# Later first-pair R2 rope projection through PSUM bank 7, with matching reorders on the PE, Scalar and Vector engines, plus load and gating order tweaks

A Trainium2 kernel in raw Bass, reviewed for correctness before it was run.

## The reference

~~~python
import math
import jax
import jax.numpy as jnp
from jax import lax
import numpy as np
D_MODEL = 1024
BATCH = 1
SEQ = 1024
DEPTH = 2
DEC_BATCH = 8
DEC_SEQ = 16
PAST_LEN = 1024
CHUNK = 64
N_A = DEPTH // 2
N_B = DEPTH - N_A
HGRN_EXPAND = 128
A_WIDTH = D_MODEL
A_HEADS = A_WIDTH // HGRN_EXPAND
A_DK = HGRN_EXPAND
A_DV = A_WIDTH // A_HEADS
B_HEADS = 16
Q_LORA = 512
KV_LORA = 256
NOPE_DIM = 128
ROPE_DIM = 64
B_DV = 128
B_WIDTH = B_HEADS * B_DV
Q_BLOCK = 128
ROPE_BASE = 10000.0
EPS = 1e-6
NEG_INF = -1e30
ATTN_SCALE = (NOPE_DIM + ROPE_DIM) ** -0.5
ALPHA = (2 * DEPTH) ** 0.25
BETA = (8 * DEPTH) ** -0.25
kernel_name = 'hybrid_hgrn2_mla_yoco_stream_step'
def rms_norm(x, g):
    xf = x.astype(jnp.float32)
    y = xf * lax.rsqrt(jnp.mean(xf * xf, axis=-1, keepdims=True) + EPS)
    return (y * g.astype(jnp.float32)).astype(x.dtype)
def layer_norm(x, g, b):
    xf = x.astype(jnp.float32)
    mu = jnp.mean(xf, axis=-1, keepdims=True)
    var = jnp.mean(jnp.square(xf - mu), axis=-1, keepdims=True)
    y = (xf - mu) * lax.rsqrt(var + EPS) * g.astype(jnp.float32) + b.astype(jnp.float32)
    return y.astype(x.dtype)
def rope(x, pos):
    half = ROPE_DIM // 2
    inv = jnp.power(ROPE_BASE, -jnp.arange(half, dtype=jnp.float32) / half)
    ang = pos.astype(jnp.float32)[:, None] * inv[None, :]
    ang = ang.reshape((ang.shape[0],) + (1,) * (x.ndim - 3) + (half,))
    cos, sin = jnp.cos(ang), jnp.sin(ang)
    xf = x.astype(jnp.float32)
    x1, x2 = xf[..., :half], xf[..., half:]
    return jnp.concatenate([x1 * cos - x2 * sin, x1 * sin + x2 * cos], axis=-1).astype(x.dtype)
def gla_chunked(q, k, v, log_f, s0, chunk):
    bsz, t, h, dk = q.shape
    dv = v.shape[-1]
    n = t // chunk
    f32 = jnp.float32
    q, k, log_f = [a.astype(f32).reshape(bsz, n, chunk, h, dk) for a in (q, k, log_f)]
    v = v.astype(f32).reshape(bsz, n, chunk, h, dv)
    b = jnp.cumsum(log_f, axis=2)
    mid = chunk // 2
    b_mid = b[:, :, mid:mid + 1]
    q_in = q * jnp.exp(b - b_mid)
    k_in = k * jnp.exp(b_mid - b)
    causal = jnp.tril(jnp.ones((chunk, chunk), dtype=bool))
    scores = jnp.einsum('bnlhk,bnshk->bnhls', q_in, k_in)
    scores = jnp.where(causal, scores, 0.0)
    o_intra = jnp.einsum('bnhls,bnshv->bnlhv', scores, v)
    b_last = b[:, :, -1]
    chunk_state = jnp.einsum('bnshk,bnshv->bnhkv', k * jnp.exp(b_last[:, :, None] - b), v)
    decay = jnp.exp(b_last)
    def step(s, inp):
        d, cs = inp
        return d[..., None] * s + cs, s
    s_final, s_prev = lax.scan(step, s0.astype(f32),
                               (jnp.moveaxis(decay, 1, 0), jnp.moveaxis(chunk_state, 1, 0)))
    s_prev = jnp.moveaxis(s_prev, 0, 1)
    o_inter = jnp.einsum('bnlhk,bnhkv->bnlhv', q * jnp.exp(b), s_prev)
    o = (o_intra + o_inter).reshape(bsz, t, h, dv)
    return o, s_final
def mixer_hgrn2(x, w_in, lb, norm_g, w_out, s0, chunk):
    bsz, t, _ = x.shape
    proj = jnp.einsum('btd,de->bte', x, w_in)
    qa, za, ia, ga = jnp.split(proj, 4, axis=-1)
    shp = (bsz, t, A_HEADS, A_DK)
    lbh = lb.reshape(A_HEADS, A_DK)
    zf = za.astype(jnp.float32).reshape(shp)
    log_f = jnp.log(lbh + (1.0 - lbh) * jax.nn.sigmoid(zf))
    k = (1.0 - lbh) * jax.nn.sigmoid(-zf)
    o, s = gla_chunked(qa.reshape(shp), k, ia.reshape(bsz, t, A_HEADS, A_DV), log_f, s0, chunk)
    o = rms_norm(o, norm_g).reshape(bsz, t, A_WIDTH).astype(x.dtype) * jax.nn.silu(ga)
    return jnp.einsum('bte,ed->btd', o, w_out), s
def shared_latent_kv(x, pos, w_dkv, kv_norm_g):
    kv = jnp.einsum('btd,de->bte', x, w_dkv)
    c = rms_norm(kv[..., :KV_LORA], kv_norm_g)
    kr = rope(kv[..., KV_LORA:], pos)
    return c, kr
def mla_queries(x, pos, w_in, q_norm_g, w_uq, w_uk):
    bsz, t, _ = x.shape
    proj = jnp.einsum('btd,de->bte', x, w_in)
    cq = rms_norm(proj[..., :Q_LORA], q_norm_g)
    gate = proj[..., Q_LORA:]
    q = jnp.einsum('btr,re->bte', cq, w_uq).reshape(bsz, t, B_HEADS, NOPE_DIM + ROPE_DIM)
    q_lat = jnp.einsum('bthn,khn->bthk', q[..., :NOPE_DIM], w_uk)
    q_rope = rope(q[..., NOPE_DIM:], pos)
    return q_lat, q_rope, gate
def latent_attend(q_lat, q_rope, c, kr, w_uv, mask):
    s = (jnp.einsum('bqhk,bsk->bhqs', q_lat, c)
         + jnp.einsum('bqhr,bsr->bhqs', q_rope, kr)).astype(jnp.float32) * ATTN_SCALE
    if mask is not None:
        s = jnp.where(mask, s, NEG_INF)
    p = jax.nn.softmax(s, axis=-1).astype(c.dtype)
    o_lat = jnp.einsum('bhqs,bsk->bqhk', p, c)
    return jnp.einsum('bqhk,khv->bqhv', o_lat, w_uv)
def attend_prompt(q_lat, q_rope, c, kr, w_uv):
    bsz, t = q_lat.shape[:2]
    nb = t // Q_BLOCK
    key_chunk = jnp.arange(t, dtype=jnp.int32) // CHUNK
    def blk(args):
        ql, qr, start = args
        q_chunk = (start + jnp.arange(Q_BLOCK, dtype=jnp.int32)) // CHUNK
        mask = key_chunk[None, :] <= q_chunk[:, None]
        return latent_attend(ql, qr, c, kr, w_uv, mask[None, None])
    to_blocks = lambda a: jnp.moveaxis(a.reshape((bsz, nb, Q_BLOCK) + a.shape[2:]), 1, 0)
    o = lax.map(blk, (to_blocks(q_lat), to_blocks(q_rope), jnp.arange(nb, dtype=jnp.int32) * Q_BLOCK))
    return jnp.moveaxis(o, 0, 1).reshape(bsz, t, B_WIDTH)
def trunk(x, pos, s0, c_past, kr_past, chunk, p):
    bsz, t, _ = x.shape
    lb_all = jnp.cumsum(jax.nn.softmax(p['lb_gamma'].astype(jnp.float32), axis=0), axis=0)
    states = []
    c_new, kr_new = None, None
    for l in range(DEPTH):
        if l < N_A:
            out, s = mixer_hgrn2(x, p['w_in_a'][l], lb_all[l], p['a_norm_g'][l], p['w_out_a'][l], s0[l], chunk)
            states.append(s)
        else:
            if l == N_A:
                c_new, kr_new = shared_latent_kv(x, pos, p['w_dkv'], p['kv_norm_g'])
            j = l - N_A
            q_lat, q_rope, gate = mla_queries(x, pos, p['w_in_b'][j], p['q_norm_g'][j], p['w_uq'][j], p['w_uk'])
            if c_past is None:
                o = attend_prompt(q_lat, q_rope, c_new, kr_new, p['w_uv'])
            else:
                c_all = jnp.concatenate([c_past.astype(c_new.dtype), c_new], axis=1)
                kr_all = jnp.concatenate([kr_past.astype(kr_new.dtype), kr_new], axis=1)
                o = latent_attend(q_lat, q_rope, c_all, kr_all, p['w_uv'], None).reshape(bsz, t, B_WIDTH)
            out = jnp.einsum('bte,ed->btd', o * jax.nn.silu(gate), p['w_out_b'][j])
        x = layer_norm(ALPHA * x + out, p['ln_g'][l], p['ln_b'][l])
    return x, jnp.stack(states), c_new, kr_new
def setup_inputs(seed: int = 0) -> dict:
    key = jax.random.key(seed)
    ks = jax.random.split(key, 20)
    nrm = lambda k, shp, s: jax.random.normal(k, shp, jnp.float32) * s
    return {
        'x_prompt': nrm(ks[0], (BATCH, SEQ, D_MODEL), 1.0),
        'x_sample': nrm(ks[1], (DEC_BATCH, DEC_SEQ, D_MODEL), 1.0),
        'state_hgrn': nrm(ks[2], (N_A, DEC_BATCH, A_HEADS, A_DK, A_DV), 0.5),
        'cache_ckv': nrm(ks[3], (DEC_BATCH, PAST_LEN, KV_LORA), 1.0),
        'cache_krope': nrm(ks[4], (DEC_BATCH, PAST_LEN, ROPE_DIM), 1.0),
        'w_in_a': nrm(ks[5], (N_A, D_MODEL, 4 * A_WIDTH), D_MODEL ** -0.5),
        'lb_gamma': nrm(ks[6], (N_A + 1, A_WIDTH), 0.1),
        'a_norm_g': 1.0 + nrm(ks[7], (N_A, A_DV), 0.02),
        'w_out_a': nrm(ks[8], (N_A, A_WIDTH, D_MODEL), BETA * A_WIDTH ** -0.5),
        'w_dkv': nrm(ks[9], (D_MODEL, KV_LORA + ROPE_DIM), D_MODEL ** -0.5),
        'kv_norm_g': 1.0 + nrm(ks[10], (KV_LORA,), 0.02),
        'w_uk': nrm(ks[11], (KV_LORA, B_HEADS, NOPE_DIM), KV_LORA ** -0.5),
        'w_uv': nrm(ks[12], (KV_LORA, B_HEADS, B_DV), KV_LORA ** -0.5),
        'w_in_b': nrm(ks[13], (N_B, D_MODEL, Q_LORA + B_WIDTH), D_MODEL ** -0.5),
        'q_norm_g': 1.0 + nrm(ks[14], (N_B, Q_LORA), 0.02),
        'w_uq': nrm(ks[15], (N_B, Q_LORA, B_HEADS * (NOPE_DIM + ROPE_DIM)), Q_LORA ** -0.5),
        'w_out_b': nrm(ks[16], (N_B, B_WIDTH, D_MODEL), BETA * B_WIDTH ** -0.5),
        'ln_g': 1.0 + nrm(ks[17], (DEPTH, D_MODEL), 0.02),
        'ln_b': nrm(ks[18], (DEPTH, D_MODEL), 0.02),
    }
def reference(x_prompt, x_sample, state_hgrn, cache_ckv, cache_krope,
              w_in_a, lb_gamma, a_norm_g, w_out_a, w_dkv, kv_norm_g, w_uk, w_uv,
              w_in_b, q_norm_g, w_uq, w_out_b, ln_g, ln_b):
    p = dict(w_in_a=w_in_a, lb_gamma=lb_gamma, a_norm_g=a_norm_g, w_out_a=w_out_a,
             w_dkv=w_dkv, kv_norm_g=kv_norm_g, w_uk=w_uk, w_uv=w_uv,
             w_in_b=w_in_b, q_norm_g=q_norm_g, w_uq=w_uq, w_out_b=w_out_b,
             ln_g=ln_g, ln_b=ln_b)
    t_p = x_prompt.shape[1]
    pos_p = jnp.arange(t_p, dtype=jnp.int32)
    s0_p = jnp.zeros((N_A, x_prompt.shape[0], A_HEADS, A_DK, A_DV), jnp.float32)
    y_prompt, state_hgrn_prompt, ckv_prompt, krope_prompt = trunk(
        x_prompt, pos_p, s0_p, None, None, CHUNK, p)
    t_s = x_sample.shape[1]
    past = cache_ckv.shape[1]
    pos_s = past + jnp.arange(t_s, dtype=jnp.int32)
    y_sample, state_hgrn_sample, ckv_sample, krope_sample = trunk(
        x_sample, pos_s, state_hgrn, cache_ckv, cache_krope, t_s, p)
    return (y_prompt, y_sample, state_hgrn_prompt, ckv_prompt, krope_prompt,
            state_hgrn_sample, ckv_sample, krope_sample)
_drawn_inputs = setup_inputs
def setup_inputs(seed=0):
    import zlib
    import numpy as np
    out = dict(_drawn_inputs(seed))
    spreads = {}
    factors = {'cache_ckv': 5.324,
     'cache_krope': 8.0,
     'a_norm_g': 8.0,
     'kv_norm_g': 2.73,
     'w_uk': 3.165,
     'q_norm_g': 8.0,
     'w_uq': 2.881}
    for name, (base, spread) in spreads.items():
        noise = np.random.default_rng([zlib.crc32(name.encode()), seed]).standard_normal(out[name].shape)
        drawn = base * np.exp(spread * noise) if base else spread * noise
        out[name] = jnp.asarray(drawn.astype(out[name].dtype))
    for name, factor in factors.items():
        out[name] = (out[name] * factor).astype(out[name].dtype)
    return out
~~~

## The kernel before

This version passed the check below.

Parts that the change does not touch are left out, as marked.

~~~python
from contextlib import ExitStack
import numpy as np
import concourse.bass as bass
from concourse import mybir
F32 = mybir.dt.float32
F32R = mybir.dt.float32r
I32 = mybir.dt.int32
ACT = mybir.ActivationFunctionType
ALU = mybir.AluOpType
AX = mybir.AxisListType
P = 128
D = 1024
KD = D // P
SEQ, NSEQ, SLEN, PAST = 1024, 8, 16, 1024
T = SEQ + NSEQ * SLEN
NT = T // P
NPB = SEQ // P
TG = 384
NTG = T // TG
CH = 64
NCH = SEQ // CH
AH = 8
HEADS, QL, KVL, RD, NOPE, DV = 16, 512, 256, 64, 128, 128
QD = NOPE + RD
EPS = 1e-6
ALPHA = 4 ** 0.25
SCALE = QD ** -0.5
MASKED = -1e30
BANK = 512
def flat(ap):
    return ap.rearrange("p a b -> p (a b)")
def shape_constants():
# ... lines 33 to 36 left out
    c["mask_prompt"] = np.tile((s <= l).astype(np.int32), (1, 4))
# ... lines 38 to 43 left out
    pos = np.concatenate([np.arange(SEQ), np.tile(PAST + np.arange(SLEN), NSEQ)]).astype(f)
# ... lines 45 to 50 left out
    c["cos_t"] = np.tile(cos.T, (4, 1))
    c["sin_t"] = np.concatenate([-sin.T, sin.T] * 2, 0)
    return c
class Core:
# ... lines 55 to 57 left out
    def clear(self):
# ... lines 59 to 66 left out
        for s in reversed(self.sems):
            self.nc.release_semaphore(s)
    def sb(self, name, shape, dt=F32):
        if self.arena:
            return self.arena.take(name, shape, dt)
        return self.ctx.enter_context(self.nc.sbuf_tensor(name, [P] + list(shape), dt))
    def sem(self, name):
        self.sems.append(self.nc.alloc_semaphore(name))
        return self.sems[-1]
    def kept_sem(self, name):
        return self.nc.alloc_semaphore(name)
# ... lines 78 to 86 left out
GLA_STEPS = ["V0", "V1", "K0", "C0", "S0", "SI", "O0", "K1", "C1", "S1", "O1", "OT0",
# ... lines 88 to 101 left out
FEW = 2816
STAGE = 4 * 2 * QD + 4 * 2 * P
EARLY = 6
# ... lines 105 to 137 left out
BESIDE_STEPS = {1: [(0, 1)], 3: [(0, 0)], 5: [(1, 1), (1, 0)], 7: [(2, 1), (2, 0)], 9: [(3, 1), (3, 0)],
                11: [(4, 1), (4, 0)], 13: [(5, 1), (5, 0)], 15: [(6, 1), (6, 0)],
                16: [(0, 2), (1, 2), (2, 2), (3, 2), (4, 2), (5, 2), (6, 2), (7, 0), (7, 1), (7, 2)]}
WARM = 8
OUT_PARTS = [(0, slice(0, EARLY), slice(0, 2)), (0, slice(EARLY, EARLY + 1), slice(0, 2)), (2, slice(0, EARLY + 1), slice(0, 1)),
             (0, slice(KD - 1, KD), slice(0, 2)), (2, slice(KD - 1, KD), slice(0, 2)), (2, slice(0, EARLY + 1), slice(1, 2))]
PARTS_OF = {0: [0, 1, 3], 1: [0, 1, 3], 2: [2, 2, 4]}
def parts_for(i, t):
    return PARTS_OF[t][0 if i < EARLY else 1 if i == EARLY else 2] + 1
def phase_mixer_a(nc, k, x_all):
    d = k.d
    w_in = d["w_in_a"][0].rearrange("(a p) e -> p a e", p=P)
    COLUMN = [D, 0, 2 * D, 3 * D]
    with ExitStack() as ctx:
# ... lines 152 to 336 left out
        def _(pe):
# ... lines 338 to 341 left out
            def step(i, h):
# ... lines 343 to 349 left out
                def out(slot, n=1):
                    return gb[:, bank, slot * P:(slot + n) * P]
                if s in ("V0", "V1"):
                    pe.wait_ge(v_out, h)
                    for j in range(4):
# ... lines 355 to 417 left out
            XG = 2 * TG // P
# ... lines 419 to 626 left out
        def _(dve):
# ... lines 628 to 663 left out
            def body(h, proj, gla):
                def bank(s):
                    return gb[:, GLA_STEPS.index(s) % 2]
                def keys(n):
                    dve.wait_ge(pe_did[f"K{n}"], h)
                    nc.vector.tensor_copy(flat(kdn[:]), bank(f"K{n}")).then_inc(out_of[f"K{n}"], 1)
                def scores(n):
                    dve.wait_ge(zeroed, 5)
                    dve.wait_ge(pe_did[f"C{n}"], h)
# ... lines 673 to 700 left out
                def normed(n):
                    w = 4 if n < 2 else 1
                    dve.wait_ge(rs_step, h * 6 + (2 * n - 4))
                    nc.vector.tensor_tensor(on[:, 0:w], osb[:, 0:w], rs[:, 0:w].rearrange("p (a o) -> p a o", o=1).broadcast_to([P, w, P]), ALU.mult).then_inc(on_ready, 1)
                def gated(s, n):
                    dve.wait_ge(pe_did[s], h)
                    w = 4 * P if n < 2 else P
# ... lines 708 to 717 left out
                if gla:
# ... lines 719 to 723 left out
                    keys(0)
                    scores(0)
                    states(0)
                    dve.wait_ge(pe_did["SI"], h)
# ... lines 728 to 743 left out
                if gla:
                    keys(1)
                    normed(0)
                    scores(1)
                    states(1)
                    if not proj:
                        low_row(4)
                    gated("OT0", 0)
                if proj:
                    dve.wait_ge(logf_done, h + 1)
# ... lines 754 to 767 left out
                if gla:
# ... lines 769 to 773 left out
                    sample_states(0)
                    gated("OT1", 1)
                    square(2)
                    if not proj:
                        low_o(2)
                    normed(2)
                    sample_states(1)
                    gated("SOT", 2)
                if not proj:
                    low_row(7)
# ... lines 784 to 823 left out
KEPT = 2 * 4 * T + 2 * 2 * SEQ + 2 * SEQ
NCOL = (QL + HEADS * DV) // P
NCQ = QL // P
KV = KVL + RD
def middle_programs(nc, k, m, kept_at, heads):
# ... lines 829 to 873 left out
    x = [Arena(nc, (sh.rest, sh.rest + 4 * D)).take("m_x0", [D]),
         Arena(nc, (sh.kvw + 4 * KD * P * 4, stage_at)).take("m_x1", [D]), behind_gain.take("m_x2", [D])]
    gain, shift = sh.gain, behind_gain.take("m_shift", [D])
    late = Arena(nc, (stage_at + STAGE * 4, acts_at), (kept_at + 4 * KEPT, kept_at + size))
    sg = late.take("m_sg", [2, T])
# ... lines 879 to 913 left out
    def columns_free(eng, i):
        if i < NCQ:
            eng.wait_ge(cq_out, i + 1)
        else:
            eng.wait_ge(gate_out, i - NCQ + 1)
    def gates_stored(eng):
        for s in gate_stored:
            eng.wait_ge(s, 16 * (HEADS // 2))
    k.gates_stored = gates_stored
    def behind_gate(j):
        t = j - 3
        return (t - 1 if 0 <= t - 1 < NPB else None), (t if 0 <= t < NT else None)
    @block.sync
    def _(sp):
        def load_columns(i):
            if i >= 2:
                sp.wait_ge(c_done, i - 1)
            sp.dma_start(c_raw[:, i % 2], w_cols[:, :, i * P:(i + 1) * P]).then_inc(c_loaded[i % 2], 16)
        def load_pair(t):
            raw, n = sh.pair_of(t)[2], 2 if t < NT - 1 else 1
            dst = raw[:].rearrange("p h a t -> p h (a t)") if n == 2 else raw[:, :, 0]
            sp.dma_start(dst, og_tiles[:, :, t * P:(t + n) * P]).then_inc(g_loaded[t // 2 % 2], 16)
        sp.dma_start(x[0][:], row("x", 0)).then_inc(x_loaded[0], 16)
        sp.dma_start(shift[:], ln_b.partition_broadcast(P)).then_inc(ln_loaded, 16)
        load_pair(4)
        sp.dma_start(x[1][:], row("x", 1)).then_inc(x_loaded[1], 16)
        sp.dma_start(x[2][:], row("x", 2)).then_inc(x_loaded[2], 16)
        load_columns(0)
        load_columns(1)
        sp.wait_ge(y_done, 4)
        load_pair(6)
        sp.wait_ge(y_done, 5)
        load_pair(8)
        sp.wait_ge(y_done, 8)
        sp.wait_ge(turned, 8)
        sp.wait_ge(stored[1], 48)
        sp.dma_start(kvw_raw[:], d["w_dkv"].rearrange("(a p) e -> p a e", p=P)).then_inc(kv_loaded, 16)
        def store_gate(j):
            sp.wait_ge(gate_out, j + 1)
            sp.dma_start(d["scratch_gate"][j], sg[:, j % 2]).then_inc(gate_stored[j % 2], 16)
        def store_kv(t):
            ckv, kr = ((d["ckv_prompt"][0, t * P:(t + 1) * P], d["krope_prompt"][0, t * P:(t + 1) * P]) if t < NPB
                       else (d["ckv_sample"].rearrange("b l e -> (b l) e"), d["krope_sample"].rearrange("b l e -> (b l) e")))
            sp.wait_ge(c_ready, t + 1)
            sp.dma_start(ckv, cn[:, t % 2]).then_inc(kv_stored[t % 2], 16)
            sp.wait_ge(kr_ready, t + 1)
            sp.dma_start(kr, krn[:, t % 2, 0]).then_inc(kv_stored[t % 2], 16)
        for i in range(NCOL):
# ... lines 962 to 1197 left out
    def _(dve):
# ... lines 1199 to 1211 left out
        def norm(t):
# ... lines 1213 to 1230 left out
            for h, c in enumerate(halves):
                dve.wait_ge(gain_done, t * 2 + 1 + h)
                nc.vector.scalar_tensor_tensor(out=xt[:, c], in0=xt[:, c], scalar=rstd[:, 0:1], in1=shift[:, c], op0=ALU.mult, op1=ALU.add).then_inc(x_ready, 1)
        norm(0)
        low_g(4)
# ... lines 1236 to 1333 left out
    block.w_loaded, block.x_loaded, block.stored = w_loaded, x_loaded, stored
    block.S = dict(wh_ready=wh_ready, wl_ready=wl_ready, first_high=first_high, first_low=first_low, gh_ready=gh_ready, gl_ready=gl_ready,
                   y_done=y_done, sum_done=sum_done, stats_done=stats_done, mv_done=mv_done, rstd_step=rstd_step,
                   x_ready=x_ready, gain_done=gain_done)
    return block
PAIRS = HEADS // 2
QB = SEQ // P
GQ = 2 * P
ORDER = [(0, 0), (0, 2), (0, 1), (0, 3), (1, 0), (1, 2), (1, 1), (1, 3)]
NG = len(ORDER)
UNITS = 2 * NG
def unit(u):
    return u // 4 * 2 + u % 2, u // 2 % 2
def place_of(u):
    G, half = unit(u)
    e, g = ORDER[G]
    return e, 2 * g + half, g
TSTEPS = [(u, i, min(4, 2 * place_of(u)[2] + 2 - i)) for u in range(UNITS)
          for i in range(1 - unit(u)[1], 2 * place_of(u)[2] + 2, 4)]
PROJ = ["QA0", "QA1", "KA0", "KA1", "QA2", "R0", "R1", "R2", "UT", "V0", "V1", "V2", "V3",
        "KB0", "QB0", "KB1", "QB1", "QB2", "QL"]
NP = len(PROJ)
PLACE = {"R1": 0, "R2": 2, "V0": 3, "V1": 4, "V2": 5, "V3": 6}
FIRST_PLACE = {"R0": 6, "QA0": 5, "KA0": 2, "KA1": 3, "QA2": 4}
FIRST_PROJ = ["R0", "R1", "QA0", "QA1", "KA0", "KA1", "QA2", "R2"] + PROJ[8:]
HIGH_COUNT = {s: sum(x[0] != "R" for x in PROJ[:i + 1]) for i, s in enumerate(PROJ)}
HIGHS = HIGH_COUNT[PROJ[-1]]
STEP = {name: i for i, name in enumerate(PROJ)}
PB = 4
TB = 3
BESIDE = {0: ("KB0", 0), 1: ("QB0", 0), 2: ("KB1", 0), 3: ("QB1", 0), 4: ("QB2", 0), 6: ("QL", 0),
          9: ("QA0", 1), 10: ("QA1", 1), 11: ("KA0", 1), 12: ("KA1", 1), 13: ("QA2", 1), 14: ("R0", 1), 15: ("R1", 1)}
SPLITS = {5: (0, 1), 6: (2, 3), 7: (4, 5)}
NE = 5
KEYS_FROM = 9
NKT = 7
def step_of(s, first):
    return FIRST_PROJ.index(s) if first else STEP[s]
def place(s, first):
    return FIRST_PLACE[s] if first and s in FIRST_PLACE else PLACE.get(s, 1)
PIECES = [2 * QD] * 4 + [2 * GQ] * 2
WPARTS = len(PIECES)
def heads_programs(nc, k, m, kept_at):
    d = k.d
    block = Programs()
    ends = nc.sbuf_top + 2 * KD * T * 4
    size = 2 * KD * D * 4
    block.weights_at = weights_at = kept_at + size + FEW + 4 * KD * P * 4
# ... lines 1382 to 1384 left out
    OUK, OUV, WW = 4 * 2 * QD, 4 * 2 * QD + 2 * GQ, STAGE
# ... lines 1386 to 1399 left out
    PLACES = [max(2 * g + 2 for i, (e, g) in enumerate(ORDER) if i % 2 == slot) for slot in range(2)]
# ... lines 1401 to 1405 left out
    bank = k.bank
    names = ("uq_loaded ukv_loaded zeroed wh_ready wl_ready table_loaded proj_done proj_high proj_out rope_cos rope_moved rope_sin rope_sum rq_high rq_out s_done masked max_done "
             "exp_done inv_done scale_go p_ready t_done t_high t_out pv_done o_out ql_stored qr_stored qs_ready").split()
    S = {n: m.sem("h_" + n) for n in names}
# ... lines 1410 to 1444 left out
    def load_w(sp, pr, first):
        if not first:
            sp.wait_ge(S["wl_ready"], pr * WPARTS)
            sp.wait_ge(S["proj_done"], pr * NP + (STEP["UT"] + 1 - NP))
        for e in range(2):
            for at, col, w in ((e * NOPE, 0, NOPE), (2 * NOPE + e * RD, NOPE, RD)):
# ... lines 1451 to 1459 left out
    def _(sp):
# ... lines 1461 to 1471 left out
        def body(pr, first, last):
# ... lines 1473 to 1476 left out
            for g in range(NG):
# ... lines 1478 to 1482 left out
                if g == (1 if last else 2):
                    if last:
                        k.samples.load_first_cache(sp)
                    sp.wait_ge(S["proj_out"], pr * NP + NP)
                    sp.dma_start(d["scratch_ql"][bass.ds(pr, 1)].rearrange("o p t -> p (o t)"), flat(qlat[:])).then_inc(S["ql_stored"], 16)
                    sp.dma_start(d["scratch_qr"][bass.ds(pr, 1)].rearrange("o p t -> p (o t)"), flat(qr[0:RD])).then_inc(S["qr_stored"], 16)
# ... lines 1489 to 1498 left out
    def _(pool):
        def body(pr, first, last):
            for u in range(UNITS):
                pool.wait_ge(S["inv_done"], pr * UNITS + u + 1)
                pool.sem_inc(S["scale_go"], 1)
                nc.gpsimd.tensor_scalar(weights_of(u), weights_of(u), rsum[:, u % PB], None, ALU.mult).then_inc(S["p_ready"], 1)
                if last and u == 6:
                    pool.wait_ge(S["proj_out"], PAIRS * NP - 1)
                    k.samples.zero_loads(pool)
                if last and u == 9:
# ... lines 1509 to 1511 left out
    def _(pe):
        def W(v, a, c):
            return v(w_h)[:, a, c], v(w_l)[:, a, c]
        def proj(pr, s, first):
            i, b = step_of(s, first), place(s, first)
            earlier = [j for j in range(i) if place((FIRST_PROJ if first else PROJ)[j], first) == b]
            if s == ("R0" if first else "QA0"):
                pe.wait_ge(S["wl_ready"], pr * WPARTS + 4)
            if s == "KA0":
                pe.wait_ge(S["wl_ready"], pr * WPARTS + WPARTS)
            if earlier:
                pe.wait_ge(S["proj_out"], pr * NP + earlier[-1] + 1)
            elif first:
                k.bank_free(pe, b)
            elif b == 1:
                pe.wait_ge(S["proj_out"], pr * NP)
            elif b < 4:
                pe.wait_ge(S["exp_done"], pr * UNITS - 1 + b // 2)
            else:
                pe.wait_ge(S["t_out"], pr * len(TSTEPS))
# ... lines 1532 to 1536 left out
            elif s[0] in "QR":
                tg = int(s[-1])
                cols = slice(tg * TG, tg * TG + TG)
                for a in range(4):
                    if s[0] == "R":
                        left = W(uq, a, slice(2 * NOPE, 2 * QD))
                    else:
                        o = NOPE * (s[1] == "B")
                        left = W(uq, a, slice(o, o + NOPE))
                    mm = product(nc, bank[:, b, 0:TG], left, (k.cq_h[:, a, cols], k.cq_l[:, a, cols]), a == 0, a == 3)
            elif s == "UT":
                for j in range(4):
                    e, a = j // 2, j % 2
                    mm = nc.tensor.transpose(bank[:, b, j * P:j * P + P], uk(w_raw)[:, a, e * P:e * P + P], k.ident[:])
            elif s[0] == "K":
                o, cols = P * (s[1] == "B"), slice(BANK * int(s[2]), BANK * int(s[2]) + BANK)
                for a in range(2):
                    mm = product(nc, bank[:, b], W(uk, a, slice(o, o + P)), (k.ct_h[:, a, cols], k.ct_l[:, a, cols]), a == 0, a == 1)
            else:
                for j in range(2):
                    cols = slice((2 * int(s[1]) + j) * P, (2 * int(s[1]) + j) * P + P)
                    for a in range(2):
                        mm = product(nc, bank[:, b, j * GQ:j * GQ + GQ], (k.ct_h[:, a, cols], k.ct_l[:, a, cols]), W(uv, a, slice(0, GQ)), a == 0, a == 1)
            mm.then_inc(S["proj_done"], 1)
        def scores(pr, u):
            e, qb, g = place_of(u)
            if u < 2:
                pe.wait_ge(S["proj_out"], pr * NP + STEP[("R1", "V0")[u]] + 1)
            else:
                pe.wait_ge(S["exp_done"], pr * UNITS + u - 1)
            if u in (0, 1, 5):
                pe.wait_ge(S["rq_out"], pr * 3 + (1, 2, 3)[min(u, 2)])
            if u in (8, 9, 13):
                pe.wait_ge(S["proj_out"], pr * NP + STEP[{8: "QB0", 9: "QB1", 13: "QB2"}[u]] + 1)
            q = slice(qb * P, qb * P + P)
            n = max(GQ, P * (qb + 1))
            w = n if n <= BANK else n // 2
            for c in range(n // w):
                out, kc = bank[:, 2 * (u % 2) + c, 0:w], slice(c * w, c * w + w)
                product(nc, out, (qn_h[:, e, q], qn_l[:, e, q]), (kt_h[:, e, kc], kt_l[:, e, kc]), True, False)
                nc.tensor.matmul(out, rq[:, e, q], k.kr_l[:, kc], start=False, stop=False)
                mm = nc.tensor.matmul(out, rq[:, e, q], k.kr_h[:, kc], start=False, stop=True)
            mm.then_inc(S["s_done"], 1)
        def turn(pr, u):
            e, qb, g = place_of(u)
            pe.wait_ge(S["p_ready"], pr * UNITS + u + 1)
            for i, (uu, place, w) in enumerate(TSTEPS):
                if uu != u:
                    continue
                if i >= TB:
                    pe.wait_ge(S["t_out"], pr * len(TSTEPS) + i - TB + 1)
                else:
                    pe.wait_ge(S["proj_out"], pr * NP + STEP[("V1", "V2", "V3")[i]] + 1)
                for j in range(w):
                    key = 2 * g + 1 - (place + j)
                    mm = nc.tensor.transpose(bank[:, 4 + i % TB, j * P:j * P + P], p[:, u % PB, key * P:(key + 1) * P], k.ident[:])
                mm.then_inc(S["t_done"], 1)
        def values(pr, G, first):
            e, g = ORDER[G]
            pe.wait_ge(S["t_out"], pr * len(TSTEPS) + last_turn(G // 2 * 4 + 2 + G % 2))
            if G == 0:
                pe.wait_ge(S["proj_out"], pr * NP + STEP["V3"] + 1)
            if G == 0 and first:
                k.bank_free(pe, 7)
            else:
                pe.wait_ge(S["o_out"], pr * NG + G)
            nb = 2 * (g + 1)
            for i in range(nb):
                b, cols = nb - 1 - i, slice(e * P, e * P + P)
                mm = product(nc, value_out(G), (v_h[:, b, cols], v_l[:, b, cols]),
                             (pt_h[G % 2][:, i], pt_l[G % 2][:, i]), i == 0, i == nb - 1)
            mm.then_inc(S["pv_done"], 1)
        for s in FIRST_PROJ[:8]:
            proj(0, s, True)
        pe.wait_ge(S["zeroed"], 4)
        def body(pr, first, last):
            for s in ("UT", "V0"):
                proj(pr, s, first)
            scores(pr, 0)
            proj(pr, "V1", first)
            scores(pr, 1)
            for s in ("V2", "V3"):
                proj(pr, s, first)
            scores(pr, 2)
            for u in range(UNITS):
                if u in BESIDE and not (last and BESIDE[u][1]):
                    s, n = BESIDE[u]
                    proj(pr + n, s, first and not n)
                if last and KEYS_FROM <= u < KEYS_FROM + NKT - 1:
                    k.samples.turn_first(pe, u - KEYS_FROM)
                if u + 3 < UNITS:
                    scores(pr, u + 3)
                if u >= 4 and u % 4 < 2:
                    values(pr, u // 4 * 2 - 2 + u % 2, first)
                turn(pr, u)
            values(pr, NG - 2, first)
            if not last:
                proj(pr + 1, "R2", False)
            else:
                k.samples.turn_first(pe, NKT - 1)
            values(pr, NG - 1, first)
        pairs(pe, body)
    def split_high(act, pr, i):
        if i == 0:
            act.wait_ge(S["uq_loaded"], pr * 64 + 64)
            if not (isinstance(pr, int) and pr == 0):
                act.wait_ge(S["proj_done"], pr * NP - 1)
        if i == 4:
            act.wait_ge(S["ukv_loaded"], pr * 32 + 32)
        round_high(nc, piece(w_h, i), piece(w_raw, i)).then_inc(S["wh_ready"], 1)
    @block.scalar
    def _(act):
        def proj(pr, s, first):
            i, b = step_of(s, first), bank[:, place(s, first)]
            if s[0] == "R":
                tg = int(s[1])
# ... lines 1653 to 1660 left out
                return
            act.wait_ge(S["proj_done"], pr * NP + i + 1)
            if s == "UT":
                nc.scalar.copy(flat(ukt[:]), b).then_inc(S["proj_high"], 1)
            elif s == "QL":
# ... lines 1666 to 1676 left out
            else:
                c = int(s[1])
                round_high(nc, flat(v_h[:, 2 * c:2 * c + 2]), b).then_inc(S["proj_high"], 1)
        def shift(pr, tg, first):
            act.wait_ge(S["rope_cos"], pr * 3 + tg + 1)
            x = bank[:, place(f"R{tg}", first), 0:TG]
# ... lines 1683 to 1685 left out
        def exp(pr, u):
            act.wait_ge(S["max_done"], pr * UNITS + u + 1)
            if u in (0, 1, 3):
                act.wait_ge(S["rq_out"], pr * 3 + (1, 2, 3)[min(u, 2)])
            if u >= PB:
                act.wait_ge(S["t_done"], pr * len(TSTEPS) + last_turn(u - PB))
            nc.scalar.activation(weights_of(u), scores_of(u), ACT.Exp, bias=mx[:, u % PB], accum_out=rsum[:, u % PB]).then_inc(S["exp_done"], 1)
        def turned(pr, u):
            for i, (uu, place, w) in enumerate(TSTEPS):
                if uu != u:
                    continue
                act.wait_ge(S["t_done"], pr * len(TSTEPS) + i + 1)
                G, half = unit(u)
                if half == 0 and G >= 2 and place == 1:
                    act.wait_ge(S["pv_done"], pr * NG + G - 1)
                q = slice(half * P, half * P + P)
                round_high(nc, pt_h[G % 2][:, place:place + w, q], bank[:, 4 + i % TB, 0:w * P].rearrange("p (a q) -> p a q", a=w)).then_inc(S["t_high"], 1)
        nc.scalar.activation(qr[:, 0, 0:1], k.ident[:, 0:1], ACT.Exp)
        shift(0, 0, True)
        shift(0, 1, True)
        for s in ("QA0", "R0", "QA1", "R1", "KA0", "KA1", "QA2"):
            proj(0, s, True)
        for x in (pt_h[0], pt_h[1], pt_l[0], pt_l[1]):
            nc.scalar.activation(x[:, 0, 0:P], k.ident[:], ACT.Identity, scale=0.0).then_inc(S["zeroed"], 1)
        shift(0, 2, True)
        def body(pr, first, last):
            def beside(u):
                if u in BESIDE and BESIDE[u][0][0] != "R" and not (last and BESIDE[u][1]):
                    s, n = BESIDE[u]
                    proj(pr + n, s, first and not n)
                if last and KEYS_FROM <= u < KEYS_FROM + NKT - 1:
                    k.samples.first_keys_high(act, u - KEYS_FROM)
            for s in ("UT", "V0", "R2"):
                proj(pr, s, first)
            exp(pr, 0)
            proj(pr, "V1", first)
            exp(pr, 1)
            for s in ("V2", "V3"):
                proj(pr, s, first)
            for u in range(UNITS):
                if u % 2 == 0:
                    beside(u)
                    if u == 0:
                        exp(pr, 2)
                if u in SPLITS and not last:
                    for i in SPLITS[u]:
                        split_high(act, pr + 1, i)
                if u % 2 and u + 3 < UNITS:
                    exp(pr, u + 3)
                turned(pr, u)
                if u % 2 == 0:
                    beside(u + 1)
                    if u + 3 < UNITS:
                        exp(pr, u + 3)
                if u >= UNITS - 2 and not last:
                    shift(pr + 1, u - UNITS + 2, False)
            if not last:
                proj(pr + 1, "R0", False)
                proj(pr + 1, "R1", False)
                shift(pr + 1, 2, False)
            else:
                k.samples.first_queries_high(act)
                k.samples.first_keys_high(act, NKT - 1)
                act.wait_ge(S["s_done"], PAIRS * UNITS)
                for n in range(NCP):
                    k.samples.cache_high(act, 0, 0, n)
# ... lines 1752 to 1756 left out
    def _(dve):
        def cosines(pr, tg, first):
            dve.wait_ge(S["proj_done"], pr * NP + step_of(f"R{tg}", first) + 1)
            x = bank[:, place(f"R{tg}", first), 0:TG]
            nc.vector.tensor_tensor(rope_part(tg, 0), x, cos[:, tg * TG:tg * TG + TG], ALU.mult).then_inc(S["rope_cos"], 1)
        def sines(pr, tg):
            dve.wait_ge(S["rope_moved"], pr * 3 + tg + 1)
            dve.sem_inc(S["proj_out"], 1)
            x = rope_part(tg, 1)
            nc.vector.tensor_tensor(x, x, sin[:, tg * TG:tg * TG + TG], ALU.mult).then_inc(S["rope_sin"], 1)
# ... lines 1767 to 1778 left out
        def proj(pr, s, first):
            i, b = STEP[s], bank[:, place(s, first)]
            dve.wait_ge(S["proj_high"], pr * HIGHS + HIGH_COUNT[s])
            if s in ("UT", "QL"):
                dve.sem_inc(S["proj_out"], 1)
            elif s[0] == "Q":
                e, tg = "AB".index(s[1]), int(s[2])
                at = (slice(None), e, slice(tg * TG, tg * TG + TG))
                scaled_low(qn_l[at], b[:, 0:TG], qn_h[at]).then_inc(S["proj_out"], 1)
            elif s[0] == "K":
                e, c = "AB".index(s[1]), int(s[2])
                at = (slice(None), e, slice(c * BANK, (c + 1) * BANK))
                round_low(nc, kt_l[at], b, kt_h[at]).then_inc(S["proj_out"], 1)
            else:
                c = int(s[1])
                round_low(nc, flat(v_l[:, 2 * c:2 * c + 2]), b, flat(v_h[:, 2 * c:2 * c + 2])).then_inc(S["proj_out"], 1)
        def largest(pr, u):
            dve.wait_ge(S["s_done"], pr * UNITS + u + 1)
            n = P * (place_of(u)[1] + 1)
            b, end = (0, n) if n <= BANK else (1, n // 2)
            nc.vector.memset(bank[0:CH, 2 * (u % 2) + b, end - CH:end], MASKED).then_inc(S["masked"], 1)
            dve.wait_ge(S["masked"], pr * UNITS + u + 1)
            if u >= PB:
                dve.wait_ge(S["exp_done"], pr * UNITS + u - PB + 1)
            nc.vector.tensor_reduce(mx[:, u % PB], scores_of(u), AX.X if n <= BANK else AX.XY, ALU.max, negate=True).then_inc(S["max_done"], 1)
        def inverted(pr, u):
            dve.wait_ge(S["exp_done"], pr * UNITS + u + 1)
            nc.vector.reciprocal(rsum[:, u % PB], rsum[:, u % PB]).then_inc(S["inv_done"], 1)
        def turned(pr, u):
            for i, (uu, place, w) in enumerate(TSTEPS):
                if uu != u:
                    continue
                dve.wait_ge(S["t_high"], pr * len(TSTEPS) + i + 1)
                G, half = unit(u)
                at = (slice(None), slice(place, place + w), slice(half * P, half * P + P))
                round_low(nc, pt_l[G % 2][at], bank[:, 4 + i % TB, 0:w * P].rearrange("p (a q) -> p a q", a=w), pt_h[G % 2][at]).then_inc(S["t_out"], 1)
        def gated(pr, G, last):
            x = gate_of(G, last)
            dve.wait_ge(S["pv_done"], pr * NG + G + 1)
            if last and G >= NG - 2:
                dve.wait_ge(last_gates_loaded, 32)
            else:
                dve.wait_ge(gate_loaded[G % 2], pr * 64 + 16 * (G // 2) + 16)
            nc.vector.tensor_tensor(x, value_out(G), x, ALU.mult).then_inc(S["o_out"], 1)
        dve.wait_ge(S["table_loaded"], 32)
        cosines(0, 0, True)
        cosines(0, 1, True)
        sines(0, 0)
        sines(0, 1)
        proj(0, "QA0", True)
        rope_low(0, 0)
        proj(0, "QA1", True)
        rope_low(0, 1)
        for s in ("KA0", "KA1", "QA2"):
            proj(0, s, True)
        cosines(0, 2, True)
        sines(0, 2)
        def body(pr, first, last):
            for s in ("UT", "V0"):
                proj(pr, s, first)
            largest(pr, 0)
            proj(pr, "V1", first)
            largest(pr, 1)
            proj(pr, "V2", first)
            inverted(pr, 0)
            proj(pr, "V3", first)
            rope_low(pr, 2)
            inverted(pr, 1)
            largest(pr, 2)
            for u in range(UNITS):
                if u % 2 == 0 and 0 < u and u + 2 < UNITS:
                    inverted(pr, u + 2)
                if u in BESIDE and not (last and BESIDE[u][1]):
                    s, n = BESIDE[u]
                    if s[0] == "R":
                        cosines(pr + 1, int(s[1]), False)
                    else:
                        proj(pr + n, s, first and not n)
                if last and KEYS_FROM <= u < KEYS_FROM + NKT - 1:
                    k.samples.first_keys_low(dve, u - KEYS_FROM)
                if (u % 2 or u == 0) and u + 2 < UNITS:
                    inverted(pr, u + 2)
                if u + 3 < UNITS:
                    largest(pr, u + 3)
                if u >= 4 and u % 4 < 2:
                    gated(pr, u // 4 * 2 - 2 + u % 2, last)
                if u in SPLITS and not last:
                    for i in SPLITS[u]:
                        split_low(dve, pr + 1, i)
                if u == UNITS - 1 and not last:
                    sines(pr + 1, 0)
                    gated(pr, NG - 2, last)
                turned(pr, u)
                if u == UNITS - 1 and last:
                    gated(pr, NG - 2, last)
            if not last:
                sines(pr + 1, 1)
                cosines(pr + 1, 2, False)
                rope_low(pr + 1, 0)
                rope_low(pr + 1, 1)
                gated(pr, NG - 1, last)
                sines(pr + 1, 2)
            else:
                k.samples.first_queries_low(dve)
                k.samples.first_keys_low(dve, NKT - 1)
                for n in range(NCP - 1):
                    k.samples.cache_low(dve, 0, 0, n)
                gated(pr, NG - 1, last)
        pairs(dve, body)
    def bank_free(pe, b):
        if b == 1:
            pe.wait_ge(S["proj_out"], PAIRS * NP)
        elif b < 4:
            pe.wait_ge(S["exp_done"], PAIRS * UNITS - 1 + b // 2)
        elif b < 7:
            pe.wait_ge(S["t_out"], PAIRS * len(TSTEPS))
# ... lines 1895 to 1901 left out
KB = PAST // P
KS = PAST + SLEN
KC = 352
KPAD = 3 * KC
QS = HEADS * SLEN
TURNS = ["W1", "W4", "W2", "W3", "K0", "K1", "K2", "K3", "K4", "K5", "K6", "W0"]
BEFORE = TURNS[:4]
NCP = 3
def samples_programs(nc, k, m, kept_at, heads):
# ... lines 1911 to 1945 left out
    S = {n: m.sem("s_" + n) for n in names}
# ... lines 1947 to 2050 left out
    def _(pe):
# ... lines 2052 to 2062 left out
        def turn(x, i, par):
# ... lines 2064 to 2072 left out
            else:
                j = int(x[1])
                turn_weights(j, i if j == 0 else i - 1, n, at)
        def scores(i, par, qt, beside):
            q = slice(qt * P, qt * P + P)
            for n, c in enumerate((1, 2, 0) if qt == 0 else (0, 1, 2)):
# ... lines 2079 to 2105 left out
        def body(i, par, first, last):
# ... lines 2107 to 2117 left out
            if first:
                scores(i, par, 0, ["K0", "K1", "K2"])
                scores(i, par, 1, ["K3", "K4", "K5"])
                for x in ("K6", "W0"):
                    turn(x, i, par)
                return
            scores(i, par, 0, ["W1", "W4", "W2"])
            pe.wait_ge(S["exp_done"], i * 2)
            scores(i, par, 1, ["W3", "K0", "K1"])
            values(i - 1, 1 - par, ["K2", "K3", "K4", "K5", "K6", "W0"])
        seqs(pe, body)
# ... lines 2129 to 2368 left out
def output_programs(nc, k, m, kept_at, middle, heads, samples):
    d = k.d
    nk, first_tiles, GP, ahead, later = HEADS, 3, 4, 7, 11
    w_rows = d["w_out_b"][0].rearrange("(a p) e -> a p e", p=P)
    og_tiles = d["scratch_og"].rearrange("h p t -> p h t")
# ... lines 2374 to 2382 left out
    def split_pair(arena, name, shape, size):
# ... lines 2384 to 2386 left out
        return both[:, 0], both[:, 1], raw[:]
    w = [split_pair(first, f"o_w{i}", [D], w_bytes) for i in range(ahead)]
    g = [split_pair(second, f"o_g{i}", [GP, first_tiles, P], g_bytes) for i in range(2)]
    g += [split_pair(third, f"o_g{i}", [GP, first_tiles, P], g_bytes) for i in range(2, nk // GP)]
    w += [split_pair(third, f"o_w{i}", [D], w_bytes) for i in range(ahead, nk)]
    x = [third.take(f"o_x{i}", [D]) for i in range(2)]
    gain = third.take("o_gain", [D])
    shift = third.take("o_shift", [D])
    stats = third.take("o_stats", [2, 6])
    mv = third.take("o_mv", [2])
# ... lines 2397 to 2411 left out
    M = middle.S
# ... lines 2413 to 2421 left out
    def _(sp):
        sp.wait_ge(samples.S["s_done"], 2 * NSEQ)
        for s in heads.og_stored:
            sp.wait_ge(s, 64 * PAIRS)
        for i in range(ahead):
            if i == 0:
                load_group(sp, 0)
# ... lines 2429 to 2433 left out
        sp.wait_ge(samples.S["o_out"], NSEQ)
        for i in range(ahead, later):
            if i % GP == 0:
                load_group(sp, i // GP)
# ... lines 2438 to 2443 left out
        sp.dma_start(gain[:], d["ln_g"][1].partition_broadcast(P)).then_inc(ln_loaded, 16)
        sp.dma_start(shift[:], d["ln_b"][1].partition_broadcast(P)).then_inc(ln_loaded, 16)
        t = first_tiles
        for i in range(nk // GP):
# ... lines 2448 to 2557 left out
    def _(dve):
        def norm(t):
# ... lines 2560 to 2592 left out
            for h, c in enumerate(halves):
                dve.wait_ge(gain_done, 2 * NT + t * 2 + 1 + h)
                nc.vector.scalar_tensor_tensor(out=xt[:, c], in0=xt[:, c], scalar=rstd[:, 0:1], in1=shift[:, c], op0=ALU.mult, op1=ALU.add).then_inc(x_ready, 1)
        for i in range(nk):
            if i % GP == 0:
                group_low(dve, i // GP)
            row_low(dve, i)
            if i == ahead - 1:
                samples.gate_values(dve)
        for i in range(nk // GP):
# ... lines 2603 to 2614 left out
INPUTS = ["state_hgrn", "cache_ckv", "cache_krope", "w_in_a", "lb_gamma", "a_norm_g", "w_out_a", "w_dkv",
          "kv_norm_g", "w_uk", "w_uv", "w_in_b", "q_norm_g", "w_uq", "w_out_b", "ln_g", "ln_b"]
OUTPUTS = {"y": (NT, P, D), "state_prompt": (1, 1, AH, P, P), "ckv_prompt": (1, SEQ, KVL), "krope_prompt": (1, SEQ, RD),
           "state_sample": (1, NSEQ, AH, P, P), "ckv_sample": (NSEQ, SLEN, KVL), "krope_sample": (NSEQ, SLEN, RD)}
SCRATCH = {"scratch_o": (AH, P, T), "scratch_x": (NT, P, D), "scratch_gate": (HEADS, P, T), "scratch_og": (HEADS, P, T),
           "scratch_ql": (PAIRS, P, 4 * P), "scratch_qr": (PAIRS, RD, 2 * P)}
def encoder(nc, d):
# ... lines 2622 to 2625 left out
    def keep(stack, name, shape, side):
        return [stack.enter_context(nc.sbuf_tensor(f"{name}_{part}", [P] + shape, F32R, side=side)) for part in "hl"]
    with nc.sbuf_tensor("ident", [P, P], F32) as k.ident, nc.psum_tensor("ps", [P, 8, BANK], F32) as k.bank:
# ... lines 2629 to 2671 left out
def kernel(**inputs):
# ... lines 2673 to 2678 left out
    d = {n: nc.dram_tensor("in_" + n, list(a.shape), mybir.dt.from_np(a.dtype), kind="ExternalInput").ap() for n, a in arrays.items()}
    d.update({n: nc.dram_tensor("out_" + n, list(s), F32, kind="ExternalOutput").ap() for n, s in OUTPUTS.items()})
    d.update({n: nc.dram_tensor(n, list(s), F32, kind="Internal").ap() for n, s in SCRATCH.items()})
# ... lines 2682 to 2687 left out
~~~

## The change

The first head pair should reach its first score matmuls sooner. The third rope projection `R2` leaves the prologue, goes into the still idle bank 7, and is issued after `UT` and `V0`; its cosine, shift, sine and rounding steps then fill gaps between the first score units. `scores` for unit 1 waits only for `V0` in the first pair. In addition the middle phase fetches the tile pair it needs before the layer-norm shift, and the last pair gates group 4 ahead of `largest(15)`.

~~~diff
--- before.py
+++ after.py
@@ -933,10 +933,10 @@
             raw, n = sh.pair_of(t)[2], 2 if t < NT - 1 else 1
             dst = raw[:].rearrange("p h a t -> p h (a t)") if n == 2 else raw[:, :, 0]
             sp.dma_start(dst, og_tiles[:, :, t * P:(t + n) * P]).then_inc(g_loaded[t // 2 % 2], 16)
         sp.dma_start(x[0][:], row("x", 0)).then_inc(x_loaded[0], 16)
+        load_pair(4)
         sp.dma_start(shift[:], ln_b.partition_broadcast(P)).then_inc(ln_loaded, 16)
-        load_pair(4)
         sp.dma_start(x[1][:], row("x", 1)).then_inc(x_loaded[1], 16)
         sp.dma_start(x[2][:], row("x", 2)).then_inc(x_loaded[2], 16)
         load_columns(0)
         load_columns(1)
@@ -1353,10 +1353,10 @@
 PROJ = ["QA0", "QA1", "KA0", "KA1", "QA2", "R0", "R1", "R2", "UT", "V0", "V1", "V2", "V3",
         "KB0", "QB0", "KB1", "QB1", "QB2", "QL"]
 NP = len(PROJ)
 PLACE = {"R1": 0, "R2": 2, "V0": 3, "V1": 4, "V2": 5, "V3": 6}
-FIRST_PLACE = {"R0": 6, "QA0": 5, "KA0": 2, "KA1": 3, "QA2": 4}
-FIRST_PROJ = ["R0", "R1", "QA0", "QA1", "KA0", "KA1", "QA2", "R2"] + PROJ[8:]
+FIRST_PLACE = {"R2": 7, "R0": 6, "QA0": 5, "KA0": 2, "KA1": 3, "QA2": 4}
+FIRST_PROJ = ["R0", "R1", "QA0", "QA1", "KA0", "KA1", "QA2", "UT", "V0", "R2"] + PROJ[10:]
 HIGH_COUNT = {s: sum(x[0] != "R" for x in PROJ[:i + 1]) for i, s in enumerate(PROJ)}
 HIGHS = HIGH_COUNT[PROJ[-1]]
 STEP = {name: i for i, name in enumerate(PROJ)}
 PB = 4
@@ -1557,12 +1557,12 @@
                     cols = slice((2 * int(s[1]) + j) * P, (2 * int(s[1]) + j) * P + P)
                     for a in range(2):
                         mm = product(nc, bank[:, b, j * GQ:j * GQ + GQ], (k.ct_h[:, a, cols], k.ct_l[:, a, cols]), W(uv, a, slice(0, GQ)), a == 0, a == 1)
             mm.then_inc(S["proj_done"], 1)
-        def scores(pr, u):
+        def scores(pr, u, first=False):
             e, qb, g = place_of(u)
             if u < 2:
-                pe.wait_ge(S["proj_out"], pr * NP + STEP[("R1", "V0")[u]] + 1)
+                pe.wait_ge(S["proj_out"], pr * NP + (STEP["R1"] if u == 0 else step_of("V0", first)) + 1)
             else:
                 pe.wait_ge(S["exp_done"], pr * UNITS + u - 1)
             if u in (0, 1, 5):
                 pe.wait_ge(S["rq_out"], pr * 3 + (1, 2, 3)[min(u, 2)])
@@ -1605,17 +1605,17 @@
                 b, cols = nb - 1 - i, slice(e * P, e * P + P)
                 mm = product(nc, value_out(G), (v_h[:, b, cols], v_l[:, b, cols]),
                              (pt_h[G % 2][:, i], pt_l[G % 2][:, i]), i == 0, i == nb - 1)
             mm.then_inc(S["pv_done"], 1)
-        for s in FIRST_PROJ[:8]:
+        for s in FIRST_PROJ[:7]:
             proj(0, s, True)
         pe.wait_ge(S["zeroed"], 4)
         def body(pr, first, last):
-            for s in ("UT", "V0"):
+            for s in ("UT", "V0", "R2") if first else ("UT", "V0"):
                 proj(pr, s, first)
             scores(pr, 0)
             proj(pr, "V1", first)
-            scores(pr, 1)
+            scores(pr, 1, first)
             for s in ("V2", "V3"):
                 proj(pr, s, first)
             scores(pr, 2)
             for u in range(UNITS):
@@ -1706,22 +1706,23 @@
         for s in ("QA0", "R0", "QA1", "R1", "KA0", "KA1", "QA2"):
             proj(0, s, True)
         for x in (pt_h[0], pt_h[1], pt_l[0], pt_l[1]):
             nc.scalar.activation(x[:, 0, 0:P], k.ident[:], ACT.Identity, scale=0.0).then_inc(S["zeroed"], 1)
-        shift(0, 2, True)
         def body(pr, first, last):
             def beside(u):
                 if u in BESIDE and BESIDE[u][0][0] != "R" and not (last and BESIDE[u][1]):
                     s, n = BESIDE[u]
                     proj(pr + n, s, first and not n)
                 if last and KEYS_FROM <= u < KEYS_FROM + NKT - 1:
                     k.samples.first_keys_high(act, u - KEYS_FROM)
-            for s in ("UT", "V0", "R2"):
+            for s in ("UT", "V0") if first else ("UT", "V0", "R2"):
                 proj(pr, s, first)
             exp(pr, 0)
             proj(pr, "V1", first)
+            if first:
+                shift(pr, 2, first)
             exp(pr, 1)
-            for s in ("V2", "V3"):
+            for s in ("V2", "V3", "R2") if first else ("V2", "V3"):
                 proj(pr, s, first)
             for u in range(UNITS):
                 if u % 2 == 0:
                     beside(u)
@@ -1830,16 +1831,18 @@
         proj(0, "QA1", True)
         rope_low(0, 1)
         for s in ("KA0", "KA1", "QA2"):
             proj(0, s, True)
-        cosines(0, 2, True)
-        sines(0, 2)
         def body(pr, first, last):
             for s in ("UT", "V0"):
                 proj(pr, s, first)
+            if first:
+                cosines(pr, 2, first)
             largest(pr, 0)
             proj(pr, "V1", first)
             largest(pr, 1)
+            if first:
+                sines(pr, 2)
             proj(pr, "V2", first)
             inverted(pr, 0)
             proj(pr, "V3", first)
             rope_low(pr, 2)
@@ -1857,11 +1860,14 @@
                 if last and KEYS_FROM <= u < KEYS_FROM + NKT - 1:
                     k.samples.first_keys_low(dve, u - KEYS_FROM)
                 if (u % 2 or u == 0) and u + 2 < UNITS:
                     inverted(pr, u + 2)
+                ahead = last and u == UNITS - 4
+                if ahead:
+                    gated(pr, u // 4 * 2 - 2, last)
                 if u + 3 < UNITS:
                     largest(pr, u + 3)
-                if u >= 4 and u % 4 < 2:
+                if u >= 4 and u % 4 < 2 and not ahead:
                     gated(pr, u // 4 * 2 - 2 + u % 2, last)
                 if u in SPLITS and not last:
                     for i in SPLITS[u]:
                         split_low(dve, pr + 1, i)
~~~

## The check

The check is the build for the chip, then a run in the instruction-level simulator with its race detector on. The run must end, and the outputs must be finite and agree with the reference within bounds. The ways it can end:

A. it passes
B. a data race: two accesses to the same memory (SBUF, PSUM or DRAM) that nothing orders, a PSUM bank conflict among them
C. a semaphore race: a wait that different increments can meet, or an increment or clear that is not ordered with a wait and can change what the wait sees
D. deadlock or hang: instructions wait on each other for ever, whether the build finds the cycle, the simulator stops, or the run times out
E. NaN or inf turns up in an output or on the way
F. wrong values: finite, but they differ from the reference by more than the check allows
G. a read of memory that was never written or still holds another tile's data, or an access out of bounds
H. the build refuses the kernel: no space, an operand or instruction that the hardware rules do not allow, or a check of the builder such as low-precision accumulation
I. the chip stops the program with an error

## The review, before the run

**DMA reorder.** `load_pair(4)` and the `shift` load swap places. They signal `g_loaded[0]` and `ln_loaded`, write different buffers, and have no wait between them. Safe.

**Bank 7.** `R2` has no earlier user in the new `FIRST_PROJ`, so `proj` calls `k.bank_free(pe, 7)`, the call `values` already made. The readers are `cosines` on Vector, then `shift` on Scalar behind `rope_cos`. `values` for G=0 waits for `proj_out` 13. `sines` posts the R2 count only after `rope_moved`, so both readers are done. Safe.

**`proj_done`.** PE order is R0, R1, QA0, QA1, KA0, KA1, QA2, UT (8), V0 (9), R2 (10), V1 (11). Scalar waits use `step_of`, and `cosines(pr, 2, first)` waits for 10. `load_w` for pair 1 waits for 9, which still covers UT. Safe.

**Banks 2 and 3.** `scores(1)` needs KA0 (5) and V0 (9) finished and waits for 9. It needs only rope group 1, through `rq_out` 2. `scores(5)` needs group 2 and waits for `rq_out` 3. Safe.

**Turn banks.** The Vector engine posts V1 as the tenth count and R2 as the eleventh, reversed from PE order. `turn` waits for 11, 12 and 13, so banks 4, 5 and 6 are free. `largest(1)` waits on `masked` before R2's `sem_inc`, so V1's count is in first.

**Deadlock.** Scalar runs UT, V0, exp 0, V1, shift 2, exp 1, V2, V3, R2. Vector runs UT, V0, cosines 2, largest 0, V1, largest 1, sines 2, V2, inverted 0, V3, rope_low 2. Each wait points to work issued earlier on the other engine. `exp(3)` still waits for `rq_out` 3.

**Early gating.** At u=12, `gated(4)` needs `values(4)`. PE issues that after `scores(15)`, which needs `exp_done` for units 0–13 only. Neither needs `largest(15)`, and `o_out` keeps its order. No cycle.

**`proj_out` at QA2 and UT: least trusted.** In the first pair the Vector counts are R0 1, R1 2, QA0 3, QA1 4, KA0 5, KA1 6, QA2 7, UT 8, V0 9. KA1 and QA2 post from engine instructions, through `round_low(...).then_inc(S["proj_out"], 1)` and `scaled_low(...).then_inc(S["proj_out"], 1)`. UT posts with a bare `dve.sem_inc(S["proj_out"], 1)`.

The Trainium skill's PSUM page says a sequencer increment waits only for earlier instructions to be dispatched, not completed.

Previously `cosines(0, 2, True)` and `sines(0, 2)` stood between QA2 and UT. `sines` waits on `rope_moved`, which follows `rope_cos`, which follows QA2 in the Vector FIFO. That chain proved the QA2 count had landed before UT's `sem_inc`. Both lines are now gone from that point.

What remains is UT's wait for `proj_high` 6. That comes from Scalar's UT copy, which waits for PE's UT. PE's UT waits only for `proj_out` 4 (QA1 out of bank 1) and for `zeroed`. Nothing leads back to Vector's KA1 or QA2 work.

So UT's increment may formally land before QA2's. PE waits for 7 in `scores(0)` and in V1, which reuses QA2's bank 4. Six counts plus UT's can meet that 7 while `scaled_low` still reads bank 4. V0's wait for 6 on bank 3 has the same ambiguity with KA1.

In simulated time the four `zeroed` activations and the UT copy probably leave QA2 ample room, so values should be right. A detector that separates sequencer increments from engine completions should reject the wait. One that treats all Vector increments as ordered would accept it.

The other bare increments remain covered: QL follows a `masked` wait after QB2, and later `sines` calls follow `rope_moved`.

**Numerics and shapes.** Arithmetic is unchanged; R2 uses 384 of bank 7's 512 columns.

Chances: A 0.39, B 0.07, C 0.45, D 0.03, E 0.01, F 0.02, G 0.01, H 0.01, I 0.01.

Forecast: C

## The result

The version failed with a semaphore race.

~~~text
SemaphoreRace: DVE (I-12584) increments semaphore 205:h_proj_out from 7 to 8 and is not ordered after PE (I-6655)'s wait for it >= 6, which can be met by DVE (I-12578) (incremented it to 5), DVE (I-12580) (incremented it to 6) and also by DVE (I-12578) (incremented it to 5) and this update: on hardware the wait may pass after either.
~~~

## The repair

A later version passed the same check. Against the failing version:

~~~diff
--- before.py
+++ after.py
@@ -1827,18 +1827,20 @@
         sines(0, 0)
         sines(0, 1)
         proj(0, "QA0", True)
         rope_low(0, 0)
         proj(0, "QA1", True)
         rope_low(0, 1)
         for s in ("KA0", "KA1", "QA2"):
             proj(0, s, True)
         def body(pr, first, last):
+            if first:
+                dve.wait_ge(S["proj_out"], step_of("UT", first))
             for s in ("UT", "V0"):
                 proj(pr, s, first)
             if first:
                 cosines(pr, 2, first)
             largest(pr, 0)
             proj(pr, "V1", first)
             largest(pr, 1)
             if first:
                 sines(pr, 2)
~~~

## Why

The fault is an increment of `proj_out` that lost its ordering when two Vector calls moved.

In the first pair the Vector engine raises `proj_out` in this order: `sines(0, 0)` 1, `sines(0, 1)` 2, QA0 3, QA1 4, KA0 5, KA1 6, QA2 7, UT 8. The Q and K counts ride on engine instructions, for example `round_low(nc, kt_l[at], b, kt_h[at]).then_inc(S["proj_out"], 1)`. UT's count is a bare `dve.sem_inc(S["proj_out"], 1)`, issued after a wait for `proj_high`.

The message fits this count. The increment "from 7 to 8" is UT's, the one to 5 is KA0's, and the one to 6 is KA1's.

The PE wait for 6 is V0's. V0 uses bank 3, as KA1 did (`"KA1": 3`, `"V0": 3`). KA1 has index 5 in `FIRST_PROJ`, so `pe.wait_ge(S["proj_out"], pr * NP + earlier[-1] + 1)` gives 6. The wait is there so that V0 does not overwrite bank 3 before Vector's KA1 step has read it.

The alternative is five counts up to KA0 plus UT's count, which also makes 6 with KA1 unfinished. Nothing shown forbids it. UT's `sem_inc` needs `proj_high` 6, which comes from Scalar's UT copy, which needs PE's UT. In the lines shown, PE's UT waits only for `proj_out` 4, from QA1 in bank 1, and for `zeroed`, which Scalar posts. That chain never passes through Vector's KA1 or QA2. PE's V0 wait follows UT on PE, but nothing orders it before UT's increment either.

The version before had `cosines(0, 2, True)` and `sines(0, 2)` between QA2 and UT. `sines` waits for `rope_moved`, from Scalar's `shift`, which waits for `rope_cos`, from a Vector instruction queued behind QA2. By the time that wait passed, KA1 and QA2 were complete. The change moved both calls behind UT and V0 and so removed this accidental fence.

The repair adds `dve.wait_ge(S["proj_out"], step_of("UT", first))` under `if first:`. `FIRST_PROJ.index("UT")` is 7, and exactly seven increments come before it in Vector's program, so the wait passes only when all seven have landed. UT's count can then never stand in for KA1's or QA2's. This is a real ordering, not a silenced check. It also closes the same doubt at the waits for 7 in V1 and `scores(0)`.

Later pairs need no such line: before their UT, `sines(pr + 1, 2)` still waits on the rope chain behind `cosines(pr + 1, 2, False)`, well after QA2.

Both added lines serve the cure. The bank 7 placement, the `scores` argument, the early `gated` call and the swapped loads stayed as they were in the version that passed, so they are not the fault.

The message names instruction numbers, not source lines; the match rests on the counts. It reports one wait, and does not say whether V1's or `scores(0)`'s would have been reported next.

## On a chip

It could do harm: the Trainium skill's PSUM page says a sequencer increment can fire once earlier work is dispatched, so V0 could write bank 3 while Vector still reads KA1 there, which that page describes as a PSUM collision with wrong data and status 1004. Whether it would happen depends on timing: Scalar's `zeroed` activations and UT copy probably give KA1 time to finish, but no chip run is shown.

## The review in hindsight

The review forecast C, and the cause it gave is the one in the message. The deciding step was to sort the `proj_out` counts into engine increments and bare ones, and then ask what had held UT's bare one back: "That chain proved the QA2 count had landed before UT's `sem_inc`. Both lines are now gone from that point."

It led with the waits for 7 and put the reported one second: "V0's wait for 6 on bank 3 has the same ambiguity with KA1." V0's wait comes first on PE and its arithmetic is equally short, so it deserved the lead.

Of the two waits for 7 that it names, only V1's guards the reuse of QA2's bank 4, as the review says; `scores(0)` writes bank 0.

The 0.39 for A came from doubt over whether the detector treats a Vector `sem_inc` as ordered behind Vector instructions still in flight. The result settles that for this case: it does not.

## What to carry to other kernels

When one semaphore is raised both by engine instructions and by a bare `sem_inc` on the same engine, check that something proves the earlier engine increments have landed before the bare one is issued; program order alone does not. Moving a call can remove that proof even if the call has no data link to the lines left behind, so look for waits inside the moved code that also served as a fence. For each wait of n, ask whether n can be reached without the count that the wait is there for. Here a wait by the incrementing engine on that semaphore, for exactly the counts it had posted so far, restored the order; when borrowing it, check that no other increment can meet that wait.
